# A change to a kernel

A Trainium2 kernel in Tile. Each change is traced through the code before it is run; then its result is given, and at the end why.

## The inputs

From the reference program:

~~~python
D_MODEL = 1024
BATCH = 1
SEQ = 512
DEPTH = 1
DEC_BATCH = 1
DEC_SEQ = 1024
PAST_LEN = 128
D_FF = 2816
MIX_WIDTH = D_MODEL
RG_WIDTH = D_MODEL // 4
RG_HEADS = 4
RG_BW = RG_WIDTH // RG_HEADS
RG_C = 8.0
CONV_W = 4
CONV_LEFT = 2
ATT_HEADS = 4
HEAD_DIM = D_MODEL // 16
ATT_WIDTH = ATT_HEADS * 2 * HEAD_DIM
F_WIDTH = MIX_WIDTH - RG_WIDTH - ATT_WIDTH
F_GROUPS = 4
F_GW = F_WIDTH // F_GROUPS
Q_BLOCK = 128
SPLITS = [RG_WIDTH, 2 * RG_WIDTH, 2 * RG_WIDTH + ATT_WIDTH, 2 * RG_WIDTH + 2 * ATT_WIDTH, 2 * RG_WIDTH + 3 * ATT_WIDTH]
V_OFF = 2 * RG_WIDTH + 2 * ATT_WIDTH
IN_WIDTH = 2 * RG_WIDTH + 3 * ATT_WIDTH + F_WIDTH
ALPHA = (2.0 * DEPTH) ** 0.25
BETA = (8.0 * DEPTH) ** -0.25
LN_EPS = 1e-5
NORM_EPS = 1e-5
kernel_name = 'hymba_rglru_diffattn_fnet_macaron_encoder'
~~~

The reference program's inputs, by name, type and shape:

~~~text
x_prompt: float32 [1, 512, 1024]
x_sample: float32 [1, 1024, 1024]
ln_g: float32 [1, 3, 1024]
ln_b: float32 [1, 3, 1024]
ffn1_wg: float32 [1, 1024, 2816]
ffn1_wu: float32 [1, 1024, 2816]
ffn1_wd: float32 [1, 2816, 1024]
ffn2_wg: float32 [1, 1024, 2816]
ffn2_wu: float32 [1, 1024, 2816]
ffn2_wd: float32 [1, 2816, 1024]
w_in: float32 [1, 1024, 2304]
conv_w: float32 [1, 4, 256]
conv_b: float32 [1, 256]
rg_wa: float32 [1, 2, 4, 64, 64]
rg_ba: float32 [1, 2, 256]
rg_wx: float32 [1, 2, 4, 64, 64]
rg_bx: float32 [1, 2, 256]
rg_lambda: float32 [1, 2, 256]
lambda_qk: float32 [1, 4, 64]
subln_g: float32 [1, 128]
w_out: float32 [1, 1024, 1024]
~~~

## The kernel

This version passes the check below. Parts that the changes do not touch are left out, as marked.

~~~python
# ... lines 1 to 6 stand in the diff
import concourse.tile as tile
from concourse import mybir
from concourse.bass_utils import run_bass_kernel_spmd
from concourse.masks import make_identity
dt = mybir.dt
F32, F32R, F16, BF16 = dt.float32, dt.float32r, dt.float16, dt.bfloat16
# ... lines 13 to 15 left out
DRAM = bass.MemoryType.DRAM
P = 128
D = 1024
KD = D // P
FF = 2816
CH = 512
SEQS = (512, 1024)
RG, HEADS, HD = 256, 4, 64
ATT = HEADS * 2 * HD
# ... lines 25 to 28 left out
OFF_Q, OFF_K, OFF_V, OFF_F = 2 * RG, 2 * RG + ATT, 2 * RG + 2 * ATT, 2 * RG + 3 * ATT
PASSES = ((0, 0), (0, 1), (1, 0))
DIST0 = 896
NCH, TPC = 3, CH // P
QC = 256
EARLY, LATE = 3, 2
# ... lines 35 to 41 left out
BATCH = 4
POOLED = lambda t: t % 2 == 0
# ... lines 44 to 52 stand in the diff
HALF = ROWS // 2
HT = HALF // 2 * P
UNITS = 5
# ... lines 56 to 63 stand in the diff
def run(steps):
    for _ in steps:
        pass
class Steps:
    def __init__(self, *parts):
        self.parts, self.done = chain(*parts), 0
# ... lines 70 to 74 left out
def along(steps, others, share):
    for n, _ in enumerate(steps):
        while others.done < int(share(n)):
            next(others, None)
    run(others)
class Kernel:
# ... lines 81 to 86 stand in the diff
        return self.ps.tile([P] + shape, F32, tag=tag, name=tag, bufs=self.banks[tag])
    @contextmanager
# ... lines 89 to 95 stand in the diff
    def split(self, hi, lo, src):
        self.nc.scalar.copy(hi, src)
        self.nc.vector.tensor_sub(lo, src, f32(hi))
    def mm3(self, out, lhs, rhs, first, last, onto=False):
        for n, (l, r) in enumerate(PASSES):
# ... lines 101 to 107 stand in the diff
        return w
    def transposed(self, xt, col, x):
        ps = self.psum("big", [KD, P])
# ... lines 111 to 139 stand in the diff
            ts = range(t0, min(t0 + BATCH, part.stop))
            n = len(ts)
            st = self.tiny("st", [3, TPC])[:, :, :n]
            mean, var, rs = (st[:, i] for i in range(3))
            if sums.shape[2] > 1:
                nc.vector.tensor_reduce(mean, sums[:, t0:t0 + n], axis=mybir.AxisListType.X, op=ALU.add)
                nc.vector.tensor_scalar(mean, mean, -1.0 / D, None, op0=ALU.mult)
            else:
                nc.vector.tensor_scalar(mean, sums[:, t0:t0 + n, 0], -1.0 / D, None, op0=ALU.mult)
            for t in ts:
                k = t - t0
                nc.scalar.activation(self.slot("b", [D], BF16), rows[t], AF.Square, bias=mean[:, k:k + 1],
                                     accum_out=var[:, k:k + 1])
            nc.vector.tensor_scalar(var, var, 1.0 / D, EPS / ALPHA ** 2, op0=ALU.mult, op1=ALU.add)
# ... lines 154 to 218 stand in the diff
        sums = self.consts.tile([P, 2, HALF, 1], F32, name=f"sums{n}")
        def load(p):
            ws = []
            for w in (wg, wu):
                raw = self.slot("w", [KD, PAIR])
                nc.sync.dma_start(raw, w[:, p * PAIR:(p + 1) * PAIR].rearrange("(k p) f -> p k f", p=P))
                ws.append(raw)
            return ws
        def load_down(p):
# ... lines 228 to 241 stand in the diff
                if k == 0:
                    x = s.a12
# ... lines 244 to 253 stand in the diff
                    nc.vector.tensor_sub(x, s.a12, s.s2)
                elif k == 5:
                    x = s.s2
                    nc.vector.tensor_sub(x, s.a11, s.a21)
                else:
                    x = s.a22
                w = self.slot("a", [2, h, P], F32R)
                self.split(w[:, 0], w[:, 1], x)
                return w
        def quarter():
            return self.slot("t", [HT])
        def product(ps, w, k, onto=False):
# ... lines 266 to 299 stand in the diff
                nc.scalar.activation(g, x, AF.Silu)
                got[i, j] = g
            else:
                g = got[i, j]
# ... lines 304 to 307 left out
        def down(got, ws, t, last):
            j, sl = t // 3, slice(t % 3 * P, (t % 3 + 1) * P)
            pd = self.psum("big", [D])
            for dh in range(2):
                cols = slice(dh * CH, (dh + 1) * CH)
                for i in range(2):
                    self.mm3(pd[:, cols], lambda l: got[i, j][:, l, sl], lambda r: ws[i][:, r, cols], i == 0, i == 1)
# ... lines 315 to 326 stand in the diff
                    w, k = todo.pop(0)
# ... lines 328 to 384 stand in the diff
        w_in = self.ins["w_in"][0]
        def block(off, out):
            made = []
            def prepare():
                made.append(self.weights(w_in[:, off:off + P].rearrange("(k p) f -> p k f", p=P)))
            def chunk(c):
                xt, w = xts[c](), made[0]
                ps = self.psum("big", [CH])
                for k in range(KD):
                    self.mm3(ps, lambda l: w[:, l, k, :], lambda r: xt[r][:, k, :], k == 0, k == KD - 1)
                q, c0 = CHUNKS[c]
                out(q, slice(c0, c0 + CH), ps)
# ... lines 397 to 410 stand in the diff
                else:
                    self.split(e[0], e[1], ps)
                for l in range(2):
                    nc.sync.dma_start(f32(self.scr["qk", q, h, j])[l, :, sl], f32(e[l]))
                self.projected.append((h, j, q, sl))
            return out
        def values(j):
# ... lines 418 to 421 left out
            def chunk(c):
                xt = xts[c]()
                q, c0 = CHUNKS[c]
                for t in range(TPC):
                    ps = self.psum("big", [2 * P])
# ... lines 427 to 433 stand in the diff
        blocks = [block(o + j * P, plain(n, j)) for n, o in (("rx", 0), ("rg", RG)) for j in range(2)]
        blocks += [block(OFF_F + j * P, plain("f", j)) for j in range(2)]
        blocks += [values(j) for j in range(2)]
# ... lines 437 to 442 stand in the diff
                if n == EARLY - 1 and c + 1 < NCH:
                    xts[c + 1]()
                chunk(c)
                yield
        for prepare, chunk in blocks[EARLY:-LATE]:
# ... lines 448 to 451 left out
        for prepare, _ in blocks[-LATE:]:
# ... lines 453 to 457 left out
    def rglru_consts(self):
        nc, ins, c = self.nc, self.ins, self.consts
# ... lines 460 to 471 left out
        l4, z, e, s2, poly = v[:, 5], v[:, 0], v[:, 1], v[:, 2], v[:, 3]
# ... lines 473 to 485 left out
        nc.vector.scalar_tensor_tensor(z, poly, 2.0, z, op0=ALU.mult, op1=ALU.add)
        self.cl = c.tile([P, 2, 2, 2], F32, name="cl")
        for j in range(2):
# ... lines 489 to 495 stand in the diff
            for hf in range(2):
                for d in range(2):
                    s = slice(hf * HD, (hf + 1) * HD)
                    nc.sync.dma_start(raw[s, d, g, :, s], self.ins[n][0][d, hf::2].rearrange("c i j -> i c j"))
        self.split(gw[0], gw[1], raw)
        return gw
    def rglru(self, q, S, gw):
# ... lines 503 to 518 stand in the diff
            hs = []
# ... lines 520 to 526 stand in the diff
                        nc.scalar.activation(o[:, c * CH:(c + 1) * CH], ps, AF.Sigmoid, bias=self.ba[:, d, g, cb:cb + 1])
# ... lines 528 to 534 stand in the diff
                nc.vector.scalar_tensor_tensor(m, m, 1.0, r, op0=ALU.add, op1=ALU.mult)
                nc.scalar.activation(m, m, AF.Sqrt, scale=SQ_SCALE)
                nc.vector.scalar_tensor_tensor(i, i, SQ_SCALE ** -0.5, xc, op0=ALU.mult, op1=ALU.mult)
                nc.vector.tensor_mul(i, i, m)
                if d == 0:
                    nc.vector.tensor_tensor_scan(m, a, i, 0.0, op0=ALU.mult, op1=ALU.add)
                else:
                    nc.vector.tensor_tensor_scan(m[:, ::-1], a[:, ::-1], i[:, ::-1], 0.0, op0=ALU.mult, op1=ALU.add)
# ... lines 543 to 562 stand in the diff
        self.lam = c.tile([P, 4], F32, name="lam")
        sm, self.nlam, self.subg = self.lam[:, 0:2], self.lam[:, 2:3], self.lam[:, 3:4]
        nc.vector.tensor_reduce(sm, lq[:, 0::2, :], axis=mybir.AxisListType.X, op=ALU.add)
        nc.scalar.activation(sm, sm, AF.Exp)
        nc.vector.tensor_sub(self.nlam, sm[:, 1:2], sm[:, 0:1])
        nc.vector.tensor_scalar_add(self.nlam, self.nlam, -LAM_INIT)
        nc.sync.dma_start(self.subg, self.ins["subln_g"][0][:, None])
# ... lines 570 to 576 stand in the diff
    def attention(self, blocks, dist, others):
        nc = self.nc
        JQ = QC // P
        def ready(q, h):
            if q == 1 and h > 0:
                return (1, KD - 1, 0) in self.mixed
            return len(self.projected) >= (2 * NCH * (h + 1) if q == 0 and h < HEADS - 1 else 2 * NCH * (HEADS - 1) + 2)
        def load(q, h):
            while not ready(q, h):
                next(others)
            S = SEQS[q]
            if S > CH:
# ... lines 589 to 595 stand in the diff
                nc.sync.dma_start(f32(qs[s]), f32(self.scr["qk", q, h, 0])[i].rearrange("(c p) s -> p c s", p=HD))
                yield
                for hl in range(2):
                    nc.sync.dma_start(f32(kd[s, hl]), f32(self.scr["qk", q, h, 1])[hl].rearrange("(c p) s -> p c s", p=HD))
                    yield
            nc.sync.dma_start(vv, self.scr["v", q][:, :, h * P:(h + 1) * P].rearrange("t p e -> p t e"))
        packs, chunks, pairs = {}, {}, []
        def scores(q, h, qb):
            S = SEQS[q]
            slope = 2.0 ** (-2 * (h + 1))
            qs, kd, _ = packs[q, h]
            j = qb % JQ
            if j == 0:
                zz = self.tiny("zz", [JQ, 2])
# ... lines 610 to 618 stand in the diff
            for c in range(2):
                ps = self.psum("big", [S]) if S > CH else both[:, c]
                for kc in range(S // CH):
# ... lines 622 to 631 left out
        def weigh(q, h, qb, sb, mx):
            NB, j = SEQS[q] // P, qb % JQ
            chunk = chunks[q, h, qb // JQ]
# ... lines 635 to 641 stand in the diff
                    chunk[1] = pairs[0][:, qb // JQ % 2]
            wt = chunk[1]
# ... lines 644 to 646 left out
            ps = self.psum("big", [NB, P])
# ... lines 648 to 651 left out
        def values(q, h, qc):
            NB = SEQS[q] // P
            zz, wt = chunks.pop((q, h, qc))
            vv = packs[q, h][2]
# ... lines 656 to 662 stand in the diff
            ms = self.tiny("ms", [2, JQ])
            nc.vector.scalar_tensor_tensor(ms[:, 0], zz[:, :, 0], EPS, zz[:, :, 0], op0=ALU.mult, op1=ALU.mult)
            yield
# ... lines 666 to 670 left out
            yield
            pb = self.psum("mm", [QC])
# ... lines 673 to 679 stand in the diff
        heads = list(dict.fromkeys((q, h) for q, h, _ in blocks))
        loads = [load(*head) for head in heads]
        run(loads[0])
        yield
        ahead, tails = [], []
        for n, block in enumerate(blocks):
# ... lines 686 to 699 left out
            yield
        for tail in tails:
            run(tail)
# ... lines 703 to 712 stand in the diff
            pieces = [(0, fp)]
            if H > N:
# ... lines 715 to 721 stand in the diff
            return fs
        ahead = folded(0)
        yield
# ... lines 725 to 730 left out
        for cb in range(2):
            fs, ab = ahead, abs_[cb]
            if cb == 0:
                ahead = folded(1)
            for t in range(0, S // P, 2):
                ps = self.psum("big", [2, 2 * P])
                for i in range(2):
# ... lines 738 to 744 stand in the diff
        def table():
            if order:
                tabs.append(self.slot("r", [2, 2, N], F32R))
                nc.sync.dma_start(f32(tabs[-1]), f32(self.scr["dft", q])[order.pop(0)])
        table()
        for tiles, sl, mirror in parts:
# ... lines 751 to 755 left out
            for t in tiles:
                table()
                tab = tabs.pop(0)
                for cs in range(2):
                    for cb in range(2):
                        self.mm3(pss[cb][:, cs if mirror else 0], lambda l: abs_[cb][l][:, t, cs * P:(cs + 1) * P],
                                 lambda r: tab[:, cs, r], t == tiles[0] and cs == 0 and (mirror or cb == 0),
# ... lines 763 to 769 stand in the diff
                    for i, to in enumerate((sl, mirror)):
                        self.split(ys[cb][0][:, to], ys[cb][1][:, to], c[:, i])
# ... lines 772 to 779 left out
    def out_proj(self, c, src, accs, beside=None):
        nc = self.nc
        w_out = self.ins["w_out"][0]
        q, c0 = CHUNKS[c]
        if beside:
# ... lines 785 to 792 stand in the diff
        for e in (0, 1, 6, 7, 2, 3, 4, 5):
            parts = range(c0, c0 + CH, QC) if 2 <= e < 6 else (c0,)
            while not all((q, e, s) in self.mixed for s in parts):
                yield
            nc.sync.dma_start(f32(yt[e]), f32(self.scr["y", q, e])[:, :, c0:c0 + CH].rearrange("a p s -> p a s"))
# ... lines 798 to 804 stand in the diff
            for t in range(TPC):
                ps = self.psum("mm", [2 * P])
# ... lines 807 to 813 stand in the diff
                nc.vector.scalar_tensor_tensor(x, ps, 1.0 / ALPHA, x, op0=ALU.mult, op1=ALU.add,
                                               accum_out=self.sums[:, c, t, dq:dq + 1])
                if beside:
                    nc.sync.dma_start(beside[t][:, sl], x)
                yield
    def run(self):
        tc, nc, ins = self.tc, self.nc, self.ins
        with ExitStack() as ctx:
            self.consts = c = ctx.enter_context(tc.tile_pool(name="consts", bufs=1))
            self.small = ctx.enter_context(tc.tile_pool(name="small", bufs=4))
            dram = ctx.enter_context(tc.tile_pool(name="dram", bufs=1, space=DRAM))
# ... lines 825 to 830 stand in the diff
            nc.vector.memset(self.ones, 1.0)
            self.sums = c.tile([P, NCH, TPC, 4], F32, name="sums")
            self.scr, self.projected, self.mixed = {}, [], {}
            for q, S in enumerate(SEQS):
                for n in ("rx", "rg", "f"):
                    self.scr[n, q] = dram.tile([2, P, S], F32, name=f"{n}_{q}")
# ... lines 837 to 850 left out
            def tables():
                yield
                pieces = [(self.scr["chan", q].rearrange("a p n -> p a n"), ins["chan"][q].rearrange("a p n -> p a n"))
                          for q in range(2)]
                pieces += [(self.scr["dft", q][t, :, cs], ins[f"dft{q}"][t, :, cs])
                           for q in range(2) for t in range(ins[f"dft{q}"].shape[0]) for cs in range(2)]
                for n, (to, table) in enumerate(pieces):
                    b = self.slot("b", [2, FN], F32R)
                    nc.gpsimd.dma_start(b, table)
# ... lines 860 to 902 stand in the diff
    return b.astype(np.uint32).view(np.float32)
# ... lines 904 to 915 left out
    for q, S in enumerate(SEQS):
        t = []
        for tiles, sl, _ in fourier_parts(S):
# ... lines 919 to 933 left out
    arrays, ins = {}, {}
# ... lines 935 to 937 left out
        ins[name] = nc.dram_tensor(f"in_{name}", a.shape, dt.from_np(a.dtype), kind="ExternalInput").ap()
    outs = [nc.dram_tensor(f"out_{i}", (1, S, D), F32, kind="ExternalOutput").ap() for i, S in enumerate(SEQS)]
# ... lines 940 to 943 left out
~~~

## The check

Each version is built for the chip and then run in the instruction-level simulator with its race detector on. The run must end, and the outputs must be finite and agree with the reference within bounds. A version can fail by a data race, a semaphore race, a deadlock, NaN or inf, wrong values, a read of memory that it has not written, or a refusal by the build. The simulator fills memory that was never written with NaN and refuses most reads of bytes that still belong to an earlier tile. Tile gives a tile its slot at its first write; tiles of one tag take their slots in the order in which the code first writes them, while other ready work may be reordered; a deadlock over slots is found when the kernel is built. The race detector takes semaphore waits and drains, with what follows from them, as order. Queue order serves between TensorE's matmuls and transposes, except in the row-tile case below; on another engine it does not order a compute instruction's write after an earlier compute instruction's read, whatever the distance. It also counts as data races, when nothing orders them, two engines on one PSUM bank and 32-partition quadrant, reads included; two matmuls from different row tiles of one tiling mode into one bank and quadrant; and two Pool instructions in which different Q7 cores both read or both write the same 16 partitions, the cores being counted from each operand's start partition. A wait on an engine's compute instruction covers its earlier compute instructions. Most reads of SBUF or PSUM bytes last written under another tensor's name are refused, padding included.

## Change 1, to the kernel above

~~~diff
--- before.py
+++ after.py
@@ -1,6 +1,6 @@
 import math
 from contextlib import ExitStack, contextmanager
-from itertools import chain, islice
+from itertools import chain, cycle, islice
 import numpy as np
 import concourse.bacc as bacc
 import concourse.bass as bass
@@ -44,9 +44,10 @@
 MIXER = lambda nc, q, qb: nc.vector
 LOOK = (2, 3)
 CHUNKS = ((0, 0), (1, 0), (1, CH))
-SLOTS = {"xt": 6, "w": 5}
-MIXER_SLOTS = {"a": 14, "r": 2, "b": 3}
-FFN_SLOTS = {"a": 12, "b": 3, "t": 8, "h": 5}
+SLOTS = {"xt": 6, "w": 5, "x": 6, "p": 2, "a": 5, "b": 2, "d": 2}
+TURNS, TURNS_LATE = "axaxapaxaxapx", "apaxaapax"
+MIXER_SLOTS = {"r": 2, "m": 4}
+FFN_SLOTS = {"t": 6, "h": 5}
 MIXER_BANKS = {"big": 3, "mm": 2}
 FFN_BANKS = {"up": 4, "big": 2}
 ROWS = sum(SEQS) // P
@@ -56,8 +57,9 @@
 PAIR = 2 * P
 NP = FF // PAIR
 SEVEN = range(7)
+STAGE = 2
 PREP = 3
-SCRATCH = 4096
+SCRATCH = 2048
 SQ_SCALE = 2.0 ** 64
 def f32(ap):
     return ap.bitcast(F32)
@@ -81,6 +83,10 @@
     def __init__(self, tc, ins, outs):
         self.tc, self.nc, self.ins, self.outs = tc, tc.nc, ins, outs
     def slot(self, tag, shape, dtype=F32):
+        if tag == "any":
+            tag = next(self.turns)
+        elif tag == "any_b":
+            tag = next(self.turns_b)
         pool, bufs = (self.shared, SLOTS) if tag in SLOTS else (self.pool, self.slots)
         return pool.tile([P] + shape, dtype, tag=tag, name=tag, bufs=bufs[tag])
     def psum(self, tag, shape):
@@ -89,7 +95,7 @@
     def phase(self, name, slots, banks):
         with self.tc.tile_pool(name=name, bufs=1, reuse_waits="tile") as self.pool, \
                 self.tc.tile_pool(name=f"{name}_ps", bufs=1, space=PSUM, reuse_waits="tile") as self.ps:
-            self.slots, self.banks = slots, banks
+            self.slots, self.banks, self.raw = slots, banks, "r" if "r" in slots else "a"
             yield
     def tiny(self, tag, shape):
         return self.small.tile([P] + shape, F32, tag=tag, name=tag)
@@ -101,7 +107,7 @@
             self.nc.tensor.matmul(out, lhs(l), rhs(r), start=first and n == 0, stop=last and n == 2, skip_group_check=onto)
     def weights(self, src):
         _, a, b = src.shape
-        raw = self.slot("r", [a, b])
+        raw = self.slot(self.raw, [a, b])
         self.nc.sync.dma_start(raw, src)
         w = self.slot("w", [2, a, b], F32R)
         self.split(w[:, 0], w[:, 1], raw)
@@ -111,29 +117,45 @@
         for k in range(KD):
             self.nc.tensor.transpose(ps[:, k, :], x[:, k * P:(k + 1) * P], self.ident)
         self.split(xt[0][:, :, col:col + P], xt[1][:, :, col:col + P], ps)
-    def load_rows(self, src):
+    def load_rows(self, src, tag):
         xs = []
         for row in src:
-            x = self.slot("a", [D])
+            x = self.slot(tag, [D])
             self.nc.sync.dma_start(x, row)
             xs.append(x)
         return xs
-    def columns(self, rows, ready=lambda: None, after=lambda: None):
+    def columns(self, rows):
         made = []
         def get():
             if not made:
-                ready()
                 made.append([self.slot("xt", [KD, CH], F32R) for _ in range(2)])
                 for t, x in enumerate(rows()):
                     self.transposed(made[0], t * P, x)
-                after()
             return made[0]
         return get
-    def ln_params(self, i):
-        p = self.slot("w", [2, D])
-        for j, n in enumerate(("ln_g", "ln_b")):
-            self.nc.sync.dma_start(p[:, j, :], self.ins[n][0][i:i + 1, :].to_broadcast([P, D]))
-        return p
+    def columns_to(self, rows, to):
+        for t, row in enumerate(rows):
+            x, = self.load_rows([row], "p")
+            yield
+            xt = [self.slot("a", [KD, P], F32R) for _ in range(2)]
+            self.transposed(xt, 0, x)
+            for l in range(2):
+                self.nc.sync.dma_start(f32(to[l])[:, :, t * P:(t + 1) * P], f32(xt[l]))
+            yield
+    def columns_from(self, src):
+        made = []
+        def get():
+            if not made:
+                made.append([self.slot("xt", [KD, CH], F32R) for _ in range(2)])
+                for x, l in zip(made[0], src):
+                    self.nc.sync.dma_start(f32(x), f32(l))
+            return made[0]
+        return get
+    def ln_params(self, i, tag):
+        ps = [self.slot(tag, [D]) for _ in range(2)]
+        for p, n in zip(ps, ("ln_g", "ln_b")):
+            self.nc.sync.dma_start(p, self.ins[n][0][i:i + 1, :].to_broadcast([P, D]))
+        return ps
     def layer_norm(self, rows, sums, params, dst=None, part=range(TPC)):
         nc = self.nc
         for t0 in part[::BATCH]:
@@ -154,65 +176,75 @@
             nc.gpsimd.tensor_tensor(rs, var, self.mhalf[:, :n], op=ALU.pow)
             for t in ts:
                 a, k = rows[t], t - t0
-                nc.vector.scalar_tensor_tensor(a, a, mean[:, k:k + 1], params[:, 0, :], op0=ALU.add, op1=ALU.mult)
+                nc.vector.scalar_tensor_tensor(a, a, mean[:, k:k + 1], params[0], op0=ALU.add, op1=ALU.mult)
             for t in ts:
                 a, k = rows[t], t - t0
                 if POOLED(t):
                     nc.scalar.activation(a, a, AF.Identity, scale=rs[:, k:k + 1])
-                    nc.gpsimd.tensor_add(a, a, params[:, 1, :])
+                    nc.gpsimd.tensor_add(a, a, params[1])
                 else:
-                    nc.vector.scalar_tensor_tensor(a, a, rs[:, k:k + 1], params[:, 1, :], op0=ALU.mult, op1=ALU.add)
+                    nc.vector.scalar_tensor_tensor(a, a, rs[:, k:k + 1], params[1], op0=ALU.mult, op1=ALU.add)
                 if dst is not None:
                     STORE(nc, t).dma_start(dst[t], a)
-    def turned(self, rows):
-        fs = []
-        for x in rows:
-            ps = self.psum("big", [KD, P])
-            for k in range(KD):
-                self.nc.tensor.transpose(ps[:, k, :], x[:, k * P:(k + 1) * P], self.ident)
-            f = self.slot("a", [KD, P])
-            self.nc.scalar.copy(f, ps)
-            fs.append(f)
-        return fs
-    def seven(self, turned):
+    def seven(self, rows, store, order, add):
         nc = self.nc
+        h = KD // 2
+        for n, r in order:
+            x, y = rows(r)
+            xa, xb, ya, yb = x[:, :CH], x[:, CH:], y[:, :CH], y[:, CH:]
+            if n == 2:
+                add.tensor_tensor(xa, ya, xa, op=ALU.subtract)
+            elif n == 3:
+                add.tensor_tensor(xa, yb, xa, op=ALU.subtract)
+            elif n == 5:
+                add.tensor_tensor(ya, yb, ya, op=ALU.subtract)
+            elif n == 6:
+                add.tensor_tensor(xb, xb, xa, op=ALU.subtract)
+            v = (xb, xa, xa, xa, yb, ya, xb)[n]
+            ps = self.psum("big", [KD, P])[:, :h]
+            for k in range(h):
+                nc.tensor.transpose(ps[:, k, :], v[:, k * P:(k + 1) * P], self.ident)
+            store(n, r, ps)
+            yield
+    def operands(self):
         xt = [self.slot("xt", [UNITS, 2, HT], F32R) for _ in range(6)]
         h = KD // 2
-        def store(n, r, x):
+        def pieces(n):
             done = 0
             while done < h:
                 u = n * h + done
                 m = min(h - done, UNITS - u % UNITS)
-                to = xt[u // UNITS][:, u % UNITS:u % UNITS + m, :, r * P:(r + 1) * P]
-                self.split(to[:, :, 0], to[:, :, 1], x[:, done:done + m])
+                yield done, done + m, xt[u // UNITS][:, u % UNITS:u % UNITS + m]
                 done += m
+        def store(n, r, ps):
+            for k0, k1, to in pieces(n):
+                to = to[:, :, :, r * P:(r + 1) * P]
+                self.split(to[:, :, 0], to[:, :, 1], ps[:, k0:k1])
         def operand(n, k):
             u = n * h + k
             return xt[u // UNITS][:, u % UNITS]
-        def steps():
-            t1s, t2s = [], []
-            for n in SEVEN:
-                for r, (f, g) in enumerate(turned):
-                    b11, b21, b12, b22 = f[:, :h], f[:, h:], g[:, :h], g[:, h:]
-                    if n in (0, 1, 4):
-                        store(n, r, (b21, b11, None, None, b22)[n])
-                        continue
-                    if n == 2:
-                        nc.vector.tensor_sub(b11, b12, b11)
-                        x = b11
-                    elif n == 3:
-                        nc.vector.tensor_sub(b11, b22, b11)
-                        x = b11
-                    elif n == 5:
-                        nc.vector.tensor_sub(b12, b22, b12)
-                        x = b12
-                    else:
-                        nc.vector.tensor_sub(b21, b21, b11)
-                        x = b21
-                    store(n, r, x)
-                yield
-        return operand, steps()
-    def ffn(self, n, which, src, dst, first=None, beside=iter(()), meanwhile=iter(())):
+        return pieces, store, operand
+    def operands_to(self, rows, scr, order):
+        def store(n, r, ps):
+            e = self.slot("a", [KD // 2, 2, P], F32R)
+            self.split(e[:, :, 0], e[:, :, 1], ps)
+            self.nc.sync.dma_start(f32(scr[n])[:, :, :, r * P:(r + 1) * P], f32(e))
+        return self.seven(rows, store, order, self.nc.vector)
+    def operands_from(self, scr):
+        pieces, _, operand = self.operands()
+        for n in SEVEN:
+            for k0, k1, to in pieces(n):
+                self.nc.sync.dma_start(f32(to), f32(scr[n])[:, k0:k1])
+        return operand
+    def pairs(self, src):
+        held = {}
+        def get(r):
+            if r not in held:
+                held.clear()
+                held[r] = self.load_rows([src[r], src[r + HALF // 2]], "p")
+            return held[r]
+        return get
+    def ffn(self, n, which, src, dst, scr, first=False, beside=iter(()), staged=iter(()), meanwhile=iter(())):
         nc = self.nc
         h = KD // 2
         wg, wu, wd = (self.ins[f"ffn{n}_{w}"][0] for w in ("wg", "wu", "wd"))
@@ -228,14 +260,16 @@
             out = []
             for i in range(2):
                 f0 = p * PAIR + i * P
-                raw = self.slot("a", [D])
-                nc.sync.dma_start(raw, wd[f0:f0 + P, :])
                 w = self.slot("w", [2, D], F32R)
-                self.split(w[:, 0], w[:, 1], raw)
+                for c0 in range(0, D, CH):
+                    raw = self.slot("d", [CH])
+                    nc.sync.dma_start(raw, wd[f0:f0 + P, c0:c0 + CH])
+                    self.split(w[:, 0, c0:c0 + CH], w[:, 1, c0:c0 + CH], raw)
                 out.append(w)
             return out
         class Weights:
-            def __init__(s, raw):
+            def __init__(s, raw, room=None):
+                s.room = room or (lambda: self.slot("b", [h, P]))
                 s.a11, s.a21 = raw[:, :h, :P], raw[:, :h, P:]
                 s.a12, s.a22 = raw[:, h:, :P], raw[:, h:, P:]
             def made(s, k):
@@ -244,10 +278,10 @@
                 elif k == 1:
                     x = s.a11
                 elif k == 2:
-                    x = s.s1 = self.slot("b", [h, P])
+                    x = s.s1 = s.room()
                     nc.vector.tensor_add(x, s.a21, s.a22)
                 elif k == 3:
-                    x = s.s2 = self.slot("b", [h, P])
+                    x = s.s2 = s.room()
                     nc.vector.tensor_sub(x, s.s1, s.a11)
                 elif k == 4:
                     x = s.s1
@@ -266,34 +300,41 @@
             for c in range(h):
                 x = operand(k, c)
                 self.mm3(ps, lambda l: w[:, l, c, :], lambda r: x[:, r], not onto and c == 0, c == h - 1, onto)
-        def up(p, m, w, got, between):
+        def up(m, w, got, between):
             b = self.psum("up", [CH])[:, :HT]
             product(b, w(), 0)
+            yield
             a = self.psum("up", [CH])[:, :HT]
             product(a, w(), 1)
             s = quarter()
             nc.scalar.copy(s, a)
             nc.vector.tensor_add(s, s, b)
             out(m, got, 0, 0, s)
+            yield
             c = self.psum("up", [CH])[:, :HT]
             product(c, w(), 2)
             p5 = quarter()
             nc.scalar.copy(p5, c)
             between()
+            yield
             product(a, w(), 3, True)
             s = quarter()
             nc.scalar.copy(s, a)
+            yield
             product(c, w(), 4, True)
             nc.vector.tensor_add(s, s, c)
             out(m, got, 0, 1, s)
             between()
+            yield
             product(a, w(), 5, True)
             nc.scalar.copy(s2 := quarter(), a)
             nc.vector.tensor_add(s2, s2, p5)
             out(m, got, 1, 1, s2)
             between()
+            yield
             product(a, w(), 6, True)
             out(m, got, 1, 0, a)
+            yield
         def out(m, got, i, j, x):
             if m == 0:
                 g = x if (i, j) != (1, 0) else quarter()
@@ -315,12 +356,11 @@
             acc = {"accum_out": sums[:, half, t, :]} if last else {}
             nc.vector.scalar_tensor_tensor(accs[t], pd, 0.5 / ALPHA, accs[t], op0=ALU.mult, op1=ALU.add, **acc)
         def norm(half, accs, parts):
-            params = self.ln_params(which)
+            params = self.ln_params(which, "p")
             for part in parts:
                 self.layer_norm(accs, sums[:, half], params, dst[half * HALF:(half + 1) * HALF], part)
                 yield
-        def prepared(ws):
-            todo = [(w, k) for w in ws for k in SEVEN]
+        def prepared(todo):
             made = []
             def get():
                 while todo and len(made) <= PREP:
@@ -328,57 +368,71 @@
                     made.append(w.made(k))
                 return made.pop(0)
             return get
+        ready = iter(())
         if first:
-            operand = first
-            accs = self.load_rows(src[:HALF])
+            rows = self.load_rows(src[:HALF], "x")
+            raws = load(0)
+            _, store, operand = self.operands()
+            ready = self.seven(lambda r: rows[r::3], store, [(k, r) for k in SEVEN for r in range(3)], nc.gpsimd)
+            run(islice(ready, 6))
         else:
             raws = load(0)
-            accs = self.load_rows(src[:HALF])
-            operand, steps = self.seven([self.turned(accs[r::3]) for r in range(3)])
-            run(steps)
-        norms = iter(())
+            operand = self.operands_from(scr[0])
+        staging = self.operands_to(self.pairs(src[HALF:]), scr[1], [(k, r) for r in range(3) for k in SEVEN])
+        norms = accs = None
         for half in range(2):
-            if first or half:
-                raws = load(0)
             tiles = []
             for p in range(NP):
-                w = prepared([Weights(r) for r in raws])
                 got = {}
+                rooms = [[], []]
+                if not p:
+                    both = [self.slot("p", [2, h, P]) for _ in raws]
+                    rooms = [[iter((b[:, 0], b[:, 1])).__next__] for b in both]
+                left = [Weights(r, *room) for r, room in zip(raws, rooms)]
                 def between():
                     if tiles:
                         tiles.pop(0)()
-                    else:
+                    elif norms:
                         next(norms, None)
-                up(p, 0, w, got, between)
-                if p + 1 < NP:
-                    raws = load(p + 1)
-                if half and p == 0:
-                    run(norms)
-                    accs = self.load_rows(src[HALF:])
-                ws = load_down(p)
-                up(p, 1, w, got, between)
-                while tiles:
-                    between()
-                next(beside, None)
-                tiles = [lambda got=got, ws=ws, t=t, last=p == NP - 1: down(got, ws, t, last) for t in range(HALF)]
-            if half == 0:
-                fs = [self.turned(self.load_rows(src[HALF:][r::3])) for r in range(3)]
-                operand, steps = self.seven(fs)
-                next(steps)
-                next(steps)
-                for _ in steps:
-                    if tiles:
-                        tiles.pop(0)()
+                    if STAGE <= p:
+                        next(staging, None)
+                if p:
+                    w = prepared([(x, k) for x in left for k in SEVEN])
+                    products = chain(*(up(m, w, got, between) for m in range(2)))
+                else:
+                    w = prepared([(x, k) for k in SEVEN for x in left])
+                    products = chain(*zip(up(0, w, got, between), up(1, w, got, between)))
+                for i, _ in enumerate(products):
+                    if not p and i % 2:
+                        run(islice(ready, 3))
+                    if i == len(SEVEN) - 1:
+                        if p + 1 < NP:
+                            raws = load(p + 1)
+                        ws = load_down(p)
                 while tiles:
                     tiles.pop(0)()
+                if p == 0:
+                    if norms:
+                        run(norms)
+                    accs = self.load_rows(src[half * HALF:(half + 1) * HALF], "x")
+                next(beside, None)
+                order = range(HALF) if p < NP - 1 else (3, 0, 1, 2, 4, 5)
+                tiles = [lambda got=got, ws=ws, t=t, last=p == NP - 1: down(got, ws, t, last) for t in order]
+            run(staging)
+            if half == 0:
+                raws = load(0)
+                operand = self.operands_from(scr[1])
+                for tile in tiles:
+                    tile()
                 norms = norm(0, accs, [range(0, 3), range(3, 6)])
+                staging = staged
             else:
                 run(beside)
-                params = norm(1, accs, [range(t, t + 1) for t in range(HALF)])
+                norms = norm(1, accs, [range(t, t + 1) for t in order])
                 for tile in tiles:
                     next(meanwhile, None)
                     tile()
-                    next(params)
+                    next(norms)
                 run(meanwhile)
     def project(self, xts):
         nc = self.nc
@@ -397,14 +451,14 @@
             return prepare, chunk
         def plain(name, j):
             def out(q, sl, ps):
-                e = self.slot("b", [CH])
+                e = self.slot("any_b", [CH])
                 nc.scalar.copy(e, ps)
                 nc.sync.dma_start(self.scr[name, q][j, :, sl], e)
             return out
         def queries_or_keys(h, j):
             sc = HD ** -0.5 * 2.0 ** (2 * (h + 1))
             def out(q, sl, ps):
-                e = [self.slot("b", [CH], F32R) for _ in range(2)]
+                e = [self.slot("any_b", [CH], F32R) for _ in range(2)]
                 if j == 0:
                     nc.scalar.mul(e[0], ps, sc)
                     nc.vector.scalar_tensor_tensor(e[1], ps, sc, f32(e[0]), op0=ALU.mult, op1=ALU.subtract)
@@ -427,7 +481,7 @@
                     for k in range(KD):
                         self.mm3(ps, lambda l: xt[l][:, k, t * P:(t + 1) * P], lambda r: made[k // 4][:, r, k % 4, :],
                                  k == 0, k == KD - 1)
-                    e = self.slot("b", [2 * P])
+                    e = self.slot("any_b", [2 * P])
                     nc.scalar.copy(e, ps)
                     nc.sync.dma_start(self.scr["v", q][c0 // P + t, :, j * 2 * P:(j + 1) * 2 * P], e)
             return prepare, chunk
@@ -437,6 +491,7 @@
         blocks += [block(o + h * P, queries_or_keys(h, j)) for h in range(HEADS) for j, o in enumerate((OFF_Q, OFF_K))]
         for prepare, _ in blocks[:EARLY]:
             prepare()
+            yield
         for c in range(NCH):
             xts[c]()
             for n, (_, chunk) in enumerate(blocks[:EARLY]):
@@ -489,7 +544,7 @@
             nc.vector.tensor_scalar(self.cl[:, j].rearrange("p a b -> p (a b)"), z, (-8.0, 8.0)[j], None, op0=ALU.mult)
     def rglru_gates(self):
         nc = self.nc
-        gw = [self.slot("a", [2, 2, 2, P], F32R) for _ in range(2)]
+        gw = [self.slot("m", [2, 2, 2, P], F32R) for _ in range(2)]
         raw = self.slot("r", [2, 2, 2, P])
         nc.vector.memset(raw, 0.0)
         for g, n in enumerate(("rg_wa", "rg_wx")):
@@ -503,16 +558,16 @@
         nc = self.nc
         nch = S // CH
         for cb in range(2):
-            rx = self.slot("a", [S])
+            rx = self.slot("any", [S])
             nc.sync.dma_start(rx, self.scr["rx", q][cb])
-            xc = self.slot("a", [S])
+            xc = self.slot("any", [S])
             nc.vector.tensor_scalar(xc, rx, self.cw[:, 2, cb:cb + 1], self.cb[:, cb:cb + 1], op0=ALU.mult, op1=ALU.add)
             for j, o in ((0, -2), (1, -1), (3, 1)):
                 d, s = slice(max(0, -o), S - max(0, o)), slice(max(0, o), S + min(0, o))
                 nc.vector.scalar_tensor_tensor(xc[:, d], rx[:, s], self.cw[:, j, cb:cb + 1], xc[:, d], op0=ALU.mult, op1=ALU.add)
             xs = []
             for c in range(nch):
-                x = self.slot("a", [2, CH], F32R)
+                x = self.slot("any", [2, CH], F32R)
                 self.split(x[:, 0], x[:, 1], xc[:, c * CH:(c + 1) * CH])
                 xs.append(x)
             yield
@@ -520,7 +575,7 @@
             for d in range(2):
                 gates = []
                 for g in range(2):
-                    o = self.slot("a", [S])
+                    o = self.slot("any", [S])
                     for c in range(nch):
                         ps = self.psum("mm", [CH])
                         self.mm3(ps, lambda l: gw[l][:, d, g, cb, :], lambda r: xs[c][:, r], True, True)
@@ -528,7 +583,7 @@
                     gates.append(o)
                     yield
                 r, i = gates
-                a, m = self.slot("a", [S]), self.slot("a", [S])
+                a, m = self.slot("any", [S]), self.slot("any", [S])
                 nc.scalar.activation(a, r, AF.Exp, scale=self.cl[:, 0, d, cb:cb + 1])
                 nc.scalar.activation(r, r, AF.Tanh, scale=self.cl[:, 1, d, cb:cb + 1])
                 nc.vector.tensor_mul(m, a, a)
@@ -543,20 +598,20 @@
                 hs.append(m)
                 yield
             nc.vector.tensor_add(hs[0], hs[0], hs[1])
-            g = self.slot("a", [S])
+            g = self.slot("any", [S])
             nc.sync.dma_start(g, self.scr["rg", q][cb])
             nc.scalar.activation(g, g, AF.Gelu_apprx_tanh)
             nc.vector.tensor_mul(g, g, hs[0])
             for c in range(nch):
                 sl = slice(c * CH, (c + 1) * CH)
-                y = self.slot("a", [2, CH], F32R)
+                y = self.slot("any", [2, CH], F32R)
                 self.split(y[:, 0], y[:, 1], g[:, sl])
                 nc.sync.dma_start(f32(self.scr["y", q, cb])[:, :, sl].rearrange("a p s -> p a s"), f32(y))
                 self.mixed[q, cb, c * CH] = 1
             yield
     def attention_consts(self):
         nc, c = self.nc, self.consts
-        lq = self.slot("b", [4, HD])
+        lq = self.slot("any_b", [4, HD])
         nc.sync.dma_start(lq.rearrange("p a b -> p (a b)"),
                           self.ins["lambda_qk"][0].rearrange("a b -> (a b)")[None, :].to_broadcast([P, 4 * HD]))
         nc.vector.tensor_mul(lq[:, 0::2, :], lq[:, 0::2, :], lq[:, 1::2, :])
@@ -570,7 +625,7 @@
         nc.vector.tensor_scalar(self.subg, self.subg, 1.0 - LAM_INIT, None, op0=ALU.mult)
     def distances(self):
         nc = self.nc
-        t, d = (self.slot("a", [DIST0 + SEQS[1]], F16) for _ in range(2))
+        t, d = (self.slot("m", [DIST0 + SEQS[1]], F16) for _ in range(2))
         nc.gpsimd.iota(t, pattern=[[-1, DIST0 + SEQS[1]]], base=DIST0, channel_multiplier=1, allow_small_or_imprecise_dtypes=True)
         nc.vector.scalar_tensor_tensor(d, t, -1.0, t, op0=ALU.mult, op1=ALU.min)
         return d
@@ -589,7 +644,7 @@
                 qv, kd = self.slot("xt", [4, S], F32R), self.slot("xt", [2, 2, S], F32R)
                 qs, vv = qv[:, 0:2], f32(qv[:, 2]).rearrange("p (b e) -> p b e", e=P)
             else:
-                qs, kd, vv = self.slot("a", [2, S], F32R), self.slot("w", [2, 2, S], F32R), self.slot("a", [S // P, P])
+                qs, kd, vv = self.slot("any", [2, S], F32R), self.slot("w", [2, 2, S], F32R), self.slot("any", [S // P, P])
             packs[q, h] = qs, kd, vv
             for i in range(2):
                 s = slice(i * HD, (i + 1) * HD)
@@ -610,9 +665,9 @@
                 chunks[q, h, qb // JQ] = [zz, None]
             zz = chunks[q, h, qb // JQ][0]
             if S > CH:
-                sb = [self.slot("a", [S]) for _ in range(2)]
+                sb = [self.slot("any", [S]) for _ in range(2)]
             else:
-                sb = self.slot("a", [2, S])
+                sb = self.slot("any", [2, S])
                 sb = [sb[:, c] for c in range(2)]
                 both = self.psum("big", [2, S])
             mx = self.tiny("mx", [4])
@@ -635,7 +690,7 @@
             zz = chunk[0]
             if j == 0:
                 if NB * QC == D:
-                    chunk[1] = self.slot("a", [NB, QC])
+                    chunk[1] = self.slot("any", [NB, QC])
                 else:
                     if qb % (2 * JQ) == 0:
                         pairs[:] = [self.slot("xt", [2, NB, QC])]
@@ -656,7 +711,7 @@
             po = self.psum("mm", [QC])
             for kb in range(NB):
                 nc.tensor.matmul(po, vv[:, kb, :], wt[:, kb, :], start=kb == 0, stop=kb == NB - 1)
-            o = self.slot("b", [2, QC])
+            o = self.slot("any_b", [2, QC])
             o, sq = o[:, 0], o[:, 1]
             nc.scalar.copy(o, po)
             nc.scalar.square(sq, po)
@@ -673,7 +728,7 @@
             for j in range(JQ):
                 nc.tensor.transpose(pb[:, j * P:(j + 1) * P], ms[:, 1, j:j + 1].to_broadcast([P, P]), self.ident)
             nc.vector.scalar_tensor_tensor(o, o, self.subg, pb, op0=ALU.mult, op1=ALU.mult)
-            y = self.slot("b", [2, QC], F32R)
+            y = self.slot("any_b", [2, QC], F32R)
             self.split(y[:, 0], y[:, 1], o)
             nc.sync.dma_start(f32(self.scr["y", q, 2 + h])[:, :, qc * QC:(qc + 1) * QC].rearrange("a p s -> p a s"), f32(y))
             self.mixed[q, 2 + h, qc * QC] = 1
@@ -703,10 +758,10 @@
     def fnet(self, q, S):
         nc = self.nc
         H, N = S // 2, FN
-        ct = self.slot("a", [2, 2 * P], F32R)
+        ct = self.slot("any", [2, 2 * P], F32R)
         nc.sync.dma_start(f32(ct), f32(self.scr["chan", q]).rearrange("a p n -> p a n"))
         def folded(cb):
-            f, fp = self.slot("a", [S]), self.slot("a", [S])
+            f, fp = self.slot("any", [S]), self.slot("any", [S])
             nc.sync.dma_start(f, self.scr["f", q][cb])
             nc.vector.tensor_add(fp[:, :H], f[:, :H], f[:, H:])
             nc.vector.tensor_sub(fp[:, H:], f[:, :H], f[:, H:])
@@ -715,7 +770,7 @@
                 nc.vector.tensor_add(f[:, :N], fp[:, :N], fp[:, N:H])
                 nc.vector.tensor_sub(fp[:, N:H], fp[:, :N], fp[:, N:H])
                 pieces = [(0, f[:, :N]), (N, fp[:, N:])]
-            fs = self.slot("w" if S > CH else "a", [2, S], F32R)
+            fs = self.slot("w" if S > CH else "any", [2, S], F32R)
             for at, x in pieces:
                 sl = slice(at, at + x.shape[1])
                 self.split(fs[:, 0, sl], fs[:, 1, sl], x)
@@ -738,7 +793,7 @@
                     self.mm3(ps[:, i, :], lambda l: fs[:, l, (t + i) * P:(t + i + 1) * P], lambda r: ct[:, r, :], True, True)
                 self.split(ab[0][:, t:t + 2], ab[1][:, t:t + 2], ps)
                 yield
-        ys = [[self.slot("a", [S], F32R) for _ in range(2)] for _ in range(2)]
+        ys = [[self.slot("any", [S], F32R) for _ in range(2)] for _ in range(2)]
         parts = fourier_parts(S)
         order = [t for tiles, _, _ in parts for t in tiles]
         tabs = []
@@ -763,7 +818,7 @@
                                  t == tiles[-1] and cs == 1 and (mirror or cb == 1))
             for cb in range(2):
                 if mirror:
-                    c = self.slot("b", [2, N])
+                    c = self.slot("any_b", [2, N])
                     nc.scalar.copy(c[:, 1], pss[cb][:, 0])
                     nc.vector.tensor_add(c[:, 0], c[:, 1], pss[cb][:, 1])
                     nc.vector.tensor_sub(c[:, 1], c[:, 1], pss[cb][:, 1])
@@ -785,8 +840,6 @@
             pairs = [self.slot("w", [2, 2, CH], F32R) for _ in range(2)]
             four = self.slot("xt", [KD // 2, 2, CH], F32R)
             yt = [p[:, i] for p in pairs for i in range(2)] + [four[:, i] for i in range(4)]
-        elif c == NCH - 1:
-            yt = [self.slot("a", [2, CH], F32R) for _ in range(KD)]
         else:
             yts = [self.slot("xt", [KD // 2, 2, CH], F32R) for _ in range(2)]
             yt = [y[:, i] for y in yts for i in range(4)]
@@ -798,7 +851,8 @@
             if e % 2:
                 yield
         if not beside:
-            accs += self.load_rows(src)
+            accs += self.load_rows(src, "x")
+            self.turns = cycle(TURNS_LATE)
         for dq in range(4):
             sl = slice(dq * 2 * P, (dq + 1) * 2 * P)
             ws = [self.weights(w_out[i * CH:(i + 1) * CH, sl].rearrange("(k p) f -> p k f", p=P)) for i in range(2)]
@@ -807,7 +861,7 @@
                 for e in range(KD):
                     self.mm3(ps, lambda l: yt[e][:, l, t * P:(t + 1) * P], lambda r: ws[e // 4][:, r, e % 4, :], e == 0, e == KD - 1)
                 if beside:
-                    x = self.slot("b", [2 * P])
+                    x = self.slot("any_b", [2 * P])
                     nc.sync.dma_start(x, src[t][:, sl])
                 else:
                     x = accs[t][:, sl]
@@ -825,6 +879,7 @@
             self.shared = ctx.enter_context(tc.tile_pool(name="shared", bufs=1))
             self.ident = c.tile([P, P], F32, name="ident")
             make_identity(nc, self.ident)
+            self.turns_b = cycle("bd")
             self.mhalf = c.tile([P, 4], F32, name="mhalf")
             nc.vector.memset(self.mhalf, -0.5)
             self.ones = c.tile([P, 1], F32, name="ones")
@@ -860,43 +915,50 @@
                     nc.sync.dma_start(f32(to), f32(b))
                     if n % 2:
                         yield
-            xts = [self.columns(lambda c=c: self.load_rows(chunk(x1, c))) for c in range(NCH)]
+            scr = [[[dram.tile([P, KD // 2, 2, HT], F32R, name=f"ops{n}{i}{k}") for k in SEVEN] for i in range(2)] for n in range(2)]
+            cols = [dram.tile([P, KD, CH], F32R, name=f"cols{l}") for l in range(2)]
+            xts = [self.columns_from(cols)] + [self.columns(lambda c=c: self.load_rows(chunk(x1, c), "x")) for c in range(1, NCH)]
+            project = self.project(xts)
             def begun():
                 xts[0]()
                 yield
+                for _ in islice(project, EARLY):
+                    yield
             with self.phase("ffn1", FFN_SLOTS, FFN_BANKS):
-                self.ffn(1, 0, xs, x1, beside=tables(), meanwhile=begun())
+                self.ffn(1, 0, xs, x1, scr[0], True, tables(), self.columns_to(chunk(x1, 0), cols), begun())
             with self.phase("mixer", MIXER_SLOTS, MIXER_BANKS):
-                first = self.mixer(xts, x1, x2, x1p, chunk)
+                self.mixer(project, x1, x2, x1p, chunk, scr[1][0])
             with self.phase("ffn2", FFN_SLOTS, FFN_BANKS):
-                self.ffn(2, 2, x2, outs, first=first)
-    def mixer(self, xts, x1, x2, x1p, chunk):
+                self.ffn(2, 2, x2, outs, scr[1])
+    def mixer(self, project, x1, x2, x1p, chunk, scr):
+        self.turns = cycle(TURNS)
         self.rglru_consts()
         self.attention_consts()
         gw = self.rglru_gates()
         recurrent = Steps(*(self.rglru(q, S, gw) for q, S in enumerate(SEQS)))
-        project = self.project(xts)
         run(islice(project, 10))
         dist = self.distances()
         along(islice(project, FIRST - 10), recurrent, RPACE)
         blocks = [[(q, h, b) for h in range(HEADS) for b in range(S // P)] for q, S in enumerate(SEQS)]
         accs = [[] for _ in range(NCH)]
+        def norm(c, rows):
+            params = self.ln_params(1, "x")
+            self.layer_norm(rows, self.sums[:, c], params, chunk(x2, c))
+        def first_norm():
+            norm(0, self.load_rows(x1p, "x"))
+            yield
+        order = [(k, r) for r in range(3) for k in SEVEN]
+        staging = self.operands_to(self.pairs(x2[:HALF]), scr, order)
         others = Steps(project, self.fnet(0, SEQS[0]), self.fnet(1, SEQS[1]),
-                       self.out_proj(0, chunk(x1, 0), None, beside=x1p), self.out_proj(1, chunk(x1, 1), accs[1]))
+                       self.out_proj(0, chunk(x1, 0), None, beside=x1p), first_norm(),
+                       self.out_proj(1, chunk(x1, 1), accs[1]))
         along(self.attention(blocks[0] + blocks[1], dist, others), others, PACE)
-        accs[0] += self.load_rows(x1p)
-        params = self.ln_params(1)
-        for c in range(2):
-            self.layer_norm(accs[c], self.sums[:, c], params, chunk(x2, c))
-        rows = accs[0] + accs[1]
-        operand, steps = self.seven([self.turned(rows[r:HALF:3]) for r in range(3)])
-        last = self.out_proj(2, chunk(x1, 2), accs[2])
-        for n, _ in enumerate(last):
-            if n >= 4:
-                next(steps, None)
-        run(steps)
-        self.layer_norm(accs[2], self.sums[:, 2], params, chunk(x2, 2))
-        return operand
+        norm(1, accs[1])
+        run(islice(staging, len(SEVEN)))
+        for _ in self.out_proj(2, chunk(x1, 2), accs[2]):
+            next(staging, None)
+        run(staging)
+        norm(2, accs[2])
 def _r12(x):
     b = np.asarray(x, np.float32).view(np.uint32).astype(np.uint64)
     b = (b + 0x7FF + ((b >> 12) & 1)) & 0xFFFFF000
~~~

### Trace

1. The diff in order.
 - Imports gain `cycle`.
 - `SLOTS` becomes xt 6, w 5, x 6, p 2, a 5, b 2, d 2. The mixer gets r 2, m 4 and the FFN t 6, h 5. `SCRATCH` halves to 2048.
 - `slot` resolves "any" and "any_b" through cyclic tag strings, and `weights` takes its raw tag from the phase.
 - `load_rows` takes a tag. `columns_to`/`columns_from` pass x1 columns through DRAM `cols`. `ln_params` becomes two [D] tiles.
 - `seven` subtracts on natural rows, then transposes. `operands`, `operands_to` and `operands_from` fill six xt tiles from PSUM or from DRAM `ops…`.
 - `load_down` loads in halves through tag d. `Weights` takes `room`.
 - `up` becomes a generator with seven yields. The FFN loop is rebuilt around `ready`, `staging` and `products`.
 - In the mixer, tags are renamed, `out_proj` uses xt for chunk 2, norms and staging are reordered, and results go to `scr` instead of a returned operand.

2. Space. xt is at most 16384 bytes ([KD, CH] fp32), times 6 is 98304. w is 8192 x 5 = 40960. x is 24576, p 8192, a 20480, b 2048 x 2 = 4096, d 4096. The shared sum is 200704. The FFN adds t 1536 x 6 = 9216 and, if h is [2, HT], 3072 x 5 = 15360, giving 225280. The mixer adds r 8192 and m 16384, also 225280. The Trainium skill's SBUF page gives 224 KiB active, 229376 bytes. Less a 2048-byte scratch that leaves about 1,900 bytes for consts and small tiles. Ident takes 512, sums 192, and the printed tiny tags with four buffers each some hundreds of bytes. Part of the consts is in omitted lines, so this sum cannot be finished; nothing printed exceeds it.

3. PSUM. "big" [KD, P] is 4096 bytes, two banks, times 2, and "up" is four banks: 8 in all. In an interleaved p=0 the live "up" tiles are b0, b1, a0, a1, then a0, a1, c0, c1, because each b dies at the `tensor_add` before c is needed. Four suffice.

4. Tag t with 6 slots. In the serial case, m=1 holds four gates from m=0 plus its own `s`, and later three plus `p5` and `s`, at most 5. Interleaved, the most is two `p5` and two `s`, 4. No slot cycle follows.

5. New `seven` arithmetic. For n=2, xa becomes ya − xa; n=3, xa becomes yb − xa; n=5, ya becomes yb − ya; n=6, xb becomes xb − xa. `v` picks xb, xa, xa, xa, yb, ya, xb. These match the old b21, b11, b12−b11, and so on, with xa, xb, ya, yb in place of b11, b21, b12, b22. GpSimd works here on SBUF rows only, which is legal. The values agree.

6. Who writes the xt operands in ffn1, and when? With `first=True`, `order` is `(k, r) for k in SEVEN for r in range(3)`, and `run(islice(ready, 6))` performs six steps: k=0 and k=1 for r=0, 1, 2. With h=4 those are units 0 to 7: all of xt[0], and positions 0, 1, 2 of xt[1] (units 5, 6, 7). Units 8 to 27 remain unwritten, and xt[2] to xt[5] have had no write at all. They are left to `run(islice(ready, 3))` inside `for i, _ in enumerate(products)`, at odd i while p is 0. The question is whether those three-step batches come before the products that need them.

7. The intended pace: i=0 and i=1 are the k=0 products of the two `up` generators; at i=1 three steps write k=2. At i=3, after the k=1 products, k=3 is written, and k=2 is then read at i=4. On that pace the operands always lead by two.

8. The actual evaluation for p=0 is `products = chain(*zip(up(0, w, got, between), up(1, w, got, between)))`. The star in a Python call expands its iterable completely before the call is made. Expanding `zip` repeatedly advances both `up` generators, and each advance executes their bodies. So all fourteen segments run before `chain` is entered, and the loop then merely iterates over fourteen `None` values. The other branch, `chain(*(up(m, w, got, between) for m in range(2)))`, expands only two generator objects and leaves their bodies unrun, so it is lazy; the two lines differ here.

9. Run by hand, half 0, p=0. Segment 1 of each `up` issues `product(b, w(), 0)`, reading units 0 to 3, written. Segment 2 issues `product(a, w(), 1)`, units 4 to 7, written. Segment 3 issues `product(c, w(), 2)`: c=0 gives u=8, `xt[1][:, 3]`, never written; c=1 gives u=9, `xt[1][:, 4]`, never written; c=2 gives u=10, `xt[2][:, 0]`, a tile without any write and hence without a slot. The middle segment `product(c, w(), 4, True)` reads units 16 to 19 in xt[3], and the last, k=6, units 24 to 27 in xt[4] and xt[5]. None has a writer earlier in the traced code.

10. Could `between()` advance `ready`? It pops `tiles` (empty at p=0), calls `norms` (None), and advances `staging` only once `STAGE <= p`. It never touches `ready`. Could Tile's reordering move the later stores in front? Dependencies follow the order in which instructions are created, so a store created after a reading matmul is a write after a read and must follow it. Neither closes the suspicion.

11. Half 1 and ffn2: `operands_from` loads all seven units for every k before the products, and `ready` is empty, so eager expansion does no harm there. The fault belongs to the first FFN, the first substantial work in the kernel, on every schedule.

12. Remaining places, briefly. `norm(1, accs[1])` needs four x rows plus two parameters, six of x 6; `first_norm` likewise. Tag p: `both` takes two at p=0, and staging pairs start from p=2, so they do not overlap. `operands_to` writes DRAM tiles under the same names that `operands_from` reads, after `run(staging)`.

13. Weighing. The step 9 reads are certain and come before anything else doubtful. Whether stopped at the slotless xt[2] or at the unwritten part of xt[1], the fault is a read of memory that was never written. The NaN fill could make it appear as NaN in PSUM, and a builder check on a slotless tile could report it at build, but the unwritten read is the direct form. The space margin is a lesser, open risk. The forecast is a read of unwritten memory.

Verdict before the run: it reads memory that it has not written, or goes out of bounds (chance of passing: 4 in 100).

### Result

The version read memory that it had not written, or went out of bounds.

~~~text
RuntimeError: Attempt to read data for sbuf tensor xt_202 (id: 20) accessed memory that's uninitialized
~~~

## Trying a fix

Steps 8 and 9 found it. The star expands `zip` before `chain` starts, so k=2 reads units 8 to 11 before `ready` writes them. `xt_202` is one of the operand tiles `operands` makes with tag xt. The expansion must become lazy; the printed star over two `up` calls only creates generators.

~~~diff
--- before.py
+++ after.py
@@ -402,5 +402,5 @@
                 else:
                     w = prepared([(x, k) for k in SEVEN for x in left])
-                    products = chain(*zip(up(0, w, got, between), up(1, w, got, between)))
+                    products = chain.from_iterable(zip(up(0, w, got, between), up(1, w, got, between)))
                 for i, _ in enumerate(products):
                     if not p and i % 2:
~~~

Each pair of segments now runs when the loop asks for it. Odd i = 2k + 1 stores k + 2, one round before it is read, and i = 9 stores k=6. The new risk is i = 6: `load` and `load_down` now precede k=4, so the sixth w tile must wait for a raw tile whose readers come later. Those readers do not need the down weights, so no slot cycle should follow. Faults in the mixer or ffn2 may still be hidden. Chance of passing: 77 in 100.

The patched version passed the check.

The check passed, so the build found no slot deadlock with `load` and `load_down` before k=4, and no hidden fault showed in the mixer or ffn2; the patched version was not run on a chip. The patch cures the fault and gives up no part of the change. "one round before it is read" in the forecast is false: k=2, stored at i=1, is read at i=4, two rounds after round 0.

## Why change 1 failed

The rule that decides the case is Python's: a starred argument is exhausted before the call begins. With it goes the rule that the message bears out, that a read must follow the write of its bytes. Before the change `run(steps)` stored all seven k before any product was traced.

A chip would be harmed too: by the code, the matmuls would multiply whatever bytes lie there. Not run.

The trace in hindsight. The forecast was right, and by the true cause. Steps 8 and 9 decided it. The message settles step 13's doubt whether NaN or a build refusal would show first: it was the direct form, an uninitialized read.

Step 7 is false in "On that pace the operands always lead by two": when the products of k=1 are traced, at i=2, only k=2 is stored beyond them, and when those of k=2 are traced, at i=4, only k=3 is, so the lead at each read is one, and at k=6 it is none. The writes and reads that step 7 lists do come in the order it gives.

Four slips do not touch the verdict. Step 1 counts `operands_to` among those that fill xt tiles, but it splits into tag a and stores to DRAM. Step 10 has `between()` call `norms` while it is None, but `elif norms:` skips the call. Step 9 calls the segment with `product(c, w(), 4, True)` the middle one, but it is the fifth of seven. Step 11 says "all seven units for every k", but each of the seven k has four units, 28 in all.

Step 2 could not be finished because const lines are left out; the patched version keeps those sizes and was built, which closes the space doubt.

To carry over. When steps become generators interleaved with the code that writes their operands, check that the call consuming them is lazy: `chain(*zip(...))` runs every generator body before the loop, while `chain.from_iterable(zip(...))` does not.
